# A change to a kernel

A Trainium2 kernel in Tile. Each change is traced through the code before it is run; then its result is given, and at the end why.

## The inputs

From the reference program:

~~~python
D_MODEL = 1024
BATCH = 1
SEQ = 2048
DEPTH = 2
N_A_LAYERS = DEPTH // 2
N_B_LAYERS = DEPTH - N_A_LAYERS
SSM_EXPAND = 2
D_INNER = SSM_EXPAND * D_MODEL
SSM_HEAD_DIM = 64
SSM_HEADS = D_INNER // SSM_HEAD_DIM
SSM_GROUPS = 4
SSM_STATE = 128
CONV_WIDTH = 4
CHUNK = 256
CONV_DIM = D_INNER + 2 * SSM_GROUPS * SSM_STATE
SSM_IN_DIM = D_INNER + CONV_DIM + SSM_HEADS
MLA_HEADS = 16
QK_NOPE = 64
QK_ROPE = 32
V_HEAD = 64
Q_LORA = 384
KV_LORA = 256
ROPE_BASE = 10000.0
Q_BLOCK = 128
MLA_IN_DIM = Q_LORA + MLA_HEADS * V_HEAD
EPS = 1e-6
kernel_name = "yoco_mamba2_mla_hybrid"
~~~

The reference program's inputs, by name, type and shape:

~~~text
x: float32 [1, 2048, 1024]
positions: int32 [1, 2048]
g_pre: float32 [2, 1024]
ssm_w_in: float32 [1, 1024, 5152]
ssm_conv_w: float32 [1, 4, 3072]
ssm_conv_b: float32 [1, 3072]
ssm_dt_bias: float32 [1, 32]
ssm_A_log: float32 [1, 32]
ssm_D: float32 [1, 32]
ssm_g_out: float32 [1, 2048]
ssm_w_out: float32 [1, 2048, 1024]
kv_g_in: float32 [1024]
kv_w_down: float32 [1024, 288]
kv_g_latent: float32 [256]
kv_w_up: float32 [256, 2048]
mla_w_in: float32 [1, 1024, 1408]
mla_g_q: float32 [1, 384]
mla_w_uq: float32 [1, 384, 1536]
mla_w_out: float32 [1, 1024, 1024]
g_final: float32 [1024]
~~~

## The kernel

This version passes the check below. Parts that the changes do not touch are left out, as marked.

~~~python
from contextlib import ExitStack, nullcontext
from itertools import zip_longest
import numpy as np
import concourse.bass as bass
import concourse.tile as tile
from concourse import mybir
from concourse._compat import with_exitstack
F32 = mybir.dt.float32
F32R = mybir.dt.float32r
BF16 = mybir.dt.bfloat16
F16 = mybir.dt.float16
I32 = mybir.dt.int32
AF = mybir.ActivationFunctionType
ALU = mybir.AluOpType
AX = mybir.AxisListType
PSUM = bass.MemoryType.PSUM
DRAM = bass.MemoryType.DRAM
P = 128
T = 2048
D = 1024
DI = 2048
G = 4
H = 32
NH = 16
EPS = 1e-6
TB = 512
NB = T // TB
KD = D // P
NEG = -1.0e30
WRAW = 5
WSP = 5
AHEAD = 10
UPS = (0, 1, 2, 3, 6, 4, 5)
SZ = 4
EV0 = ['big', 'Xp', 'big', 'Sp', 'wsp']
EV1 = ['big', 'yT', 'Xp', 'big', 'Sp']
HELD = 2
READY = 4
TURN = 2
MSCALE = 64.0
LN16 = 2.772588722239781
MAGIC = 12582912.0
XSCALE = 1024.0
CSCALE = 2048.0
TINY = 2.0 ** -100
TWO_PI = 6.283185307179586
PI_LO = 3.1415925
INV = [
# ... lines 49 to 53 left out
PACKED = (("ident", P), ("triu", P), ("mask", P), ("g0", KD), ("go", 16), ("cw", 96), ("cb", 24),
          ("g1", KD), ("gk", KD), ("gkl", 2), ("gqs", 3), ("inv", 1),
          ("dtb", H), ("ea", H), ("Dsk", H))
PACK = sum(n for _, n in PACKED)
C1, C2, C3 = 6.28125, 1.93500518798828125e-3, 3.01991598196e-7
class Net:
    def __init__(self, tc, a):
        self.tc, self.nc, self.a = tc, tc.nc, a
        self.n = 0
        self.late = ["y", "Xd", "st0", "st1", "y", "Xd", "st2", "st3"]
    def name(self, s):
        self.n += 1
        return f"{s}_{self.n}"
    def t(self, pool, tag, shape, dt=F32, bufs=None):
        return pool.tile(shape, dt, name=self.name(tag), tag=tag, bufs=bufs)
    def mm3(self, out, l_hi, l_lo, r_hi, r_lo, start, stop):
        mm = self.nc.tensor.matmul
        mm(out, l_hi, r_hi, start=start, stop=False)
        mm(out, l_hi, r_lo, start=False, stop=False)
        mm(out, l_lo, r_hi, start=False, stop=stop)
# ... lines 74 to 86 left out
    def split(self, hi, lo, src, scale=None):
        nc = self.nc
        if scale is None:
            nc.scalar.activation(hi, src, AF.Copy)
            nc.vector.tensor_tensor(lo, src, hi.bitcast(F32), ALU.subtract)
        else:
            nc.scalar.activation(hi, src, AF.Copy, scale=scale)
            nc.vector.scalar_tensor_tensor(lo, src, scale, hi.bitcast(F32), ALU.mult, ALU.subtract)
    def pair16(self, hi, lo, src, scale=1.0):
        self.nc.scalar.activation(hi, src, AF.Copy, scale=scale)
        self.nc.vector.scalar_tensor_tensor(lo, src, scale, hi, ALU.mult, ALU.subtract)
    def kept(self, d, k, made, last):
        if k not in made:
            with self.tc.high_priority(AHEAD):
                c = min(2, last - k)
                u = self.t(self.wp, "wsp", [P, c, 2, d.shape[3]], F16, bufs=WSP)
                self.nc.sync.dma_start(u, d[k:k + c].rearrange("k p s c -> p k s c"))
            for j in range(c):
                made[k + j] = u[:, j, 0], u[:, j, 1]
        return made[k]
    def kept_late(self, d):
        with self.tc.high_priority(AHEAD):
            tag = self.late[0]
            self.late = self.late[1:] + self.late[:1]
            u = self.t(self.sp, tag, [P, 2, TB], F16, bufs=1 if tag[:2] == "st" else 2)
            self.nc.sync.dma_start(u, d)
        return u[:, 0], u[:, 1]
# ... lines 114 to 127 left out
    def w_in(self, kind, g, k):
        w = self.a["ssm_w_in"][k * P:(k + 1) * P]
        if kind == 0:
            return w[:, DI + DI:DI + DI + 1024].rearrange("p (n q c) -> p n q c", n=2, q=G)[:, :, g, :]
        c0 = (2 - kind) * DI + g * 512
        return w[:, c0:c0 + 512]
    def scan(self, g, kinds, place, hold=False, early=0):
        nc = self.nc
        ss = self.t(self.sm, "ss", [P, 3, 4], bufs=2)
        todo = [(kind, i, 4 if kind == 0 else 2) for kind in kinds for i in range(2 if kind == 0 else 4)]
        def fetch(kind, i, per):
            x, n = place(kind), D // per
            for j in range(per):
                d = x[:, j * n:(j + 1) * n]
                nc.sync.dma_start(d.rearrange("p (n c) -> p n c", n=2) if kind == 0 else d,
                                  self.w_in(kind, g, per * i + j))
                if hold:
                    self.held[kind, g, per * i + j] = d
            return x
# ... lines 147 to 164 left out
    def settle(self):
        for d, u in self.owed:
            self.nc.sync.dma_start(d, u)
        self.owed = []
# ... lines 169 to 193 left out
    def rsqrt(self, pool, ms, n):
# ... lines 195 to 209 left out
        return y
    def rows_rms(self, tiles, junk, width):
        nc = self.nc
        ms = self.t(self.sm, "ms", [P, 4])
        for i, (x, j) in enumerate(zip(tiles, junk)):
            nc.scalar.activation(j, x, AF.Square, scale=float(width) ** -0.5,
                                 accum_out=ms[:, i:i + 1])
        return self.rsqrt(self.sm, ms[:, :len(tiles)], len(tiles))
    def transposed(self, tiles, k, tag="tr"):
        ps = self.t(self.pp, tag, [P, TB], bufs=4)
        for i, x in enumerate(tiles):
            self.nc.tensor.transpose(ps[:, i * P:(i + 1) * P], x[:, k * P:(k + 1) * P], self.ident)
        return ps
    def constants(self, cp):
        nc, a = self.nc, self.a
        self.pack = cp.tile([P, PACK], F32, name="pack")
        self.idb = cp.tile([P, P], BF16, name="idb")
        self.mk = cp.tile([P, P], BF16, name="mk")
        at = 0
        for name, n in PACKED:
            setattr(self, name, self.pack[:, at:at + n])
            at += n
    def layer_constants(self, cp):
# ... lines 233 to 237 left out
        self.ones_r = cp.tile([P, P], F32R, name="ones")
        self.ones = self.ones_r.bitcast(F32)
        nc.vector.memset(self.ones, 1.0)
        self.halo = cp.tile([P, 24, 3], F32, name="halo")
        nc.vector.memset(self.halo, 0.0)
        self.halfpi = cp.tile([P, 1], F32, name="halfpi")
        nc.vector.memset(self.halfpi, TWO_PI / 4)
        self.wdt = cp.tile([P, KD, 2, H], F16, name="wdt")
        self.up, self.down = (cp.tile([P, G, 3], F32, name=n) for n in ("up", "down"))
        self.half = cp.tile([P, G], F32, name="half")
        self.xdown = cp.tile([P, 1], F32, name="xdown")
        self.gou, self.wod = (cp.tile([P, n], F32, name=m) for m, n in (("gou", 16), ("wod", G)))
        self.ku = cp.tile([P, 1], F32, name="ku")
        self.gains = cp.tile([P, 2 * KD + 2 + 3 + 2], F32, name="gains")
        at = 0
# ... lines 253 to 255 left out
        self.mdown = cp.tile([P, 5], F32, name="mdown")
        self.kdown, self.qdown, self.ddown, self.gdown, self.ghalf = (self.mdown[:, i:i + 1] for i in range(5))
        self.dtdown = cp.tile([P, 1], F32, name="dtdown")
        ss = self.t(self.sm, "ss", [P, 3, 4], bufs=2)[:, 0, :2]
        junk = self.t(self.sp, "yt", [P, D], BF16, bufs=2)
# ... lines 261 to 274 left out
    def layers(self):
        with ExitStack() as ctx:
            tc = self.tc
            early = ExitStack()
            self.hh = early.enter_context(tc.tile_pool(name="hh", bufs=8, side="right"))
            self.wp = ctx.enter_context(tc.tile_pool(name="wp", bufs=4))
            self.sp = ctx.enter_context(tc.tile_pool(name="sp", bufs=2))
            cp = ctx.enter_context(tc.tile_pool(name="fc", bufs=1))
            self.fd = ctx.enter_context(tc.tile_pool(name="fd", bufs=2, space=DRAM))
            self.mamba(cp)
            self.mla(early)
    def mamba(self, cp):
# ... lines 287 to 292 left out
        self.held, self.owed = {}, []
        first = [self.t(self.sp, "big", [P, D], bufs=2) for _ in range(2)]
        first += [self.t(self.hh, "hs", [P, D], bufs=4) for _ in range(4)]
        first += [self.t(self.sp, "yT", [P, D], bufs=4) for _ in range(4)]
        def later(kind):
            return self.t(self.hh, "hx", [P, D], bufs=4)
        def together(*parts):
            for group in zip_longest(*parts):
                yield
        def beneath(part, *others):
            for _ in part:
                for other in others:
                    next(other, None)
                yield
        def behind(part, n):
            for _ in range(n):
                yield
            yield from part
# ... lines 311 to 317 left out
        def thinned(part, n):
            for m, _ in enumerate(part):
                yield
                if m % n == n - 1:
                    yield
# ... lines 323 to 363 left out
    def second_weights(self):
# ... lines 365 to 367 left out
        def make(todo):
            raws = []
            for m, (src, gain, d) in enumerate(todo):
# ... lines 371 to 380 left out
                yield
        def rows(w, k, c0, n):
            return w[k * P:(k + 1) * P, c0:c0 + n]
        w_in = a["mla_w_in"]
# ... lines 385 to 434 left out
    def second_powers(self):
        nc, v, a = self.nc, self.nc.vector, self.a
        ss, first = self.t(self.sm, "hs", [P, 53], bufs=1), (0, 4, 13, 21, 45)
        def rows(w, k, c0, n):
            return w[k * P:(k + 1) * P, c0:c0 + n]
        pieces = [(rows(a["kv_w_up"], k, c * TB, TB), self.gkl[:, k:k + 1], ((0, 0, TB),))
# ... lines 441 to 447 left out
        at, raws = list(first), []
# ... lines 449 to 481 left out
        for gain, made, i in ((self.gkl, self.gklu, 0), (self.gqs, self.gqu, 1), (self.gk, self.gku, 2),
                              (self.g1, self.g1u, 3)):
            v.tensor_scalar(made, gain, up[:, i:i + 1], None, ALU.mult)
        v.tensor_scalar(self.gklv, self.gkl, 16.0, None, ALU.mult)
        v.tensor_scalar(self.kdown, down[:, 0:1], self.ku, 1.0 / CSCALE, ALU.mult, ALU.mult)
# ... lines 487 to 490 left out
    def load_x(self, b, src, tag="hx"):
# ... lines 492 to 497 left out
        for c in range(parts):
            for i, x in enumerate(xs):
                v = x[:, c * D // parts:(c + 1) * D // parts]
                if parts > 1 and i == 3:
                    nc.scalar.activation(v, v, AF.Copy, scale=r[:, i:i + 1])
                else:
                    nc.vector.tensor_scalar(v, v, r[:, i:i + 1], None, ALU.mult)
    def prep(self, b, gain=None, tag="tr", each=4):
        xs = self.xn.pop(b)
        self.xT[b] = []
        for k in range(KD):
            ps = self.transposed(xs, k, tag)
            u = self.t(self.xq, "xT", [P, 2, TB], F16, bufs=8)
            self.pair16(u[:, 0, :], u[:, 1, :], ps, XSCALE if gain is None else gain[:, k:k + 1])
            self.xT[b].append(u)
            if k % each == each - 1:
                yield
    def xbc(self, b, g):
        nc, xT = self.nc, self.xT[b]
        outs = []
        for kind, chans, tag, bufs in ((0, [16 + g, 20 + g], "BC", 4), (1, [4 * g + j for j in range(4)], "xs", 8)):
            banks, made = [self.t(self.pp, "mm", [P, TB], bufs=4) for _ in chans], {}
            def weights(k):
                return self.wpair(b, kind, g, k, made)
            def product(bank, k, i, w, start, stop):
                s = slice(i * P, (i + 1) * P)
                self.mm3(bank, w[0][:, s], w[1][:, s], xT[k][:, 0, :], xT[k][:, 1, :], start, stop)
            def evacuate(bank, i):
                ch = chans[i]
                raw = self.t(self.sp, "craw", [P, TB + 3], bufs=3)
                nc.gpsimd.tensor_copy(raw[:, 0:3], self.halo[:, ch, :])
                nc.scalar.activation(raw[:, 3:], bank, AF.Copy, scale=self.down[:, g, kind:kind + 1])
                nc.gpsimd.tensor_copy(self.halo[:, ch, :], raw[:, TB:TB + 3])
                acc = self.t(self.sp, "cacc", [P, TB], bufs=2)
                wk = [self.cw[:, 4 * ch + k:4 * ch + k + 1] for k in range(4)]
# ... lines 533 to 537 left out
                nc.vector.scalar_tensor_tensor(o, o, 1.0, acc, ALU.add, ALU.mult)
                outs.append(o)
            yield from self.sweep(KD, banks, weights, product, evacuate)
        self.conv[b, g] = outs
    def zgate(self, b, g):
        nc, xT = self.nc, self.xT[b]
        banks, out, made = [self.t(self.pp, "mm", [P, TB], bufs=4) for _ in range(4)], [], {}
        def weights(k):
            return self.wpair(b, 2, g, k, made)
        def product(bank, k, i, w, start, stop):
            s = slice(i * P, (i + 1) * P)
            self.mm3(bank, xT[k][:, 0, s], xT[k][:, 1, s], *w, start, stop)
        def evacuate(bank, i):
            sz = self.t(self.sp, "sz", [P, TB], bufs=SZ)
            nc.scalar.activation(sz, bank, AF.Tanh, scale=self.half[:, g:g + 1])
            nc.vector.scalar_tensor_tensor(sz, sz, 1.0, bank, ALU.add, ALU.mult)
            out.append(sz)
        yield from self.sweep(KD, banks, weights, product, evacuate)
        self.sz[b, g] = out
    def rows_out(self, g, n, j):
        r0 = g * 512 + j * P
        return self.a["ssm_w_out"][r0:r0 + P, n * TB:(n + 1) * TB]
    def out_power(self, g):
# ... lines 561 to 563 left out
        for m, (n, j) in enumerate(pieces):
            while len(raws) < min(m + 2, 8):
                raws.append(self.t(self.wp, "wraw", [P, TB], bufs=WRAW))
                nc.sync.dma_start(raws[-1], self.rows_out(g, *pieces[len(raws) - 1]))
            nc.scalar.activation(self.t(self.sp, "yt", [P, D], BF16, bufs=2)[:, :TB], raws[m], AF.Square,
                                 scale=self.go[:, 4 * g + j:4 * g + j + 1], accum_out=ss[:, m:m + 1])
            yield
        tot, up = (self.t(self.sm, m, [P, 1], bufs=1) for m in ("wt", "wu"))
        v.tensor_reduce(tot, ss, AX.X, ALU.add)
        self.powers(tot, 1, up, self.wod[:, g:g + 1])
        v.tensor_scalar(self.gou[:, 4 * g:4 * g + 4], self.go[:, 4 * g:4 * g + 4], up, None, ALU.mult)
        v.tensor_scalar(self.wod[:, g:g + 1], self.wod[:, g:g + 1], 0.5, None, ALU.mult)
        yield
    def w_out(self, b, g, n, j, made):
        if j in made:
            return made.pop(j)
        nc = self.nc
        with self.tc.high_priority(AHEAD):
# ... lines 582 to 589 left out
            if b == 1:
# ... lines 591 to 594 left out
                for i in range(2):
                    self.pair16(u[:, i, 0], u[:, i, 1], raws[i], self.gou[:, 4 * g + j + i:4 * g + j + i + 1])
                self.owed.append((d, u))
            else:
                self.settle()
                nc.sync.dma_start(u, d)
        made[j + 1] = u[:, 1, 0], u[:, 1, 1]
        return u[:, 0, 0], u[:, 0, 1]
    def outp(self, b, g):
        nc, a, t0 = self.nc, self.a, b * TB
        if g == 0:
            self.hs[b] = [self.t(self.hh, "hs", [P, D], bufs=4) for _ in range(4)]
            for i in range(4):
                nc.sync.dma_start(self.hs[b][i], a["x"][t0 + i * P:t0 + (i + 1) * P, :])
        hs, yT, rr = self.hs[b], self.yT.pop((b, g)), self.rr.pop((b, g))
        for n in range(2):
            banks = [self.t(self.pp, "mm", [P, TB], bufs=4) for _ in range(4)]
            made = {}
            def weights(j):
                return self.w_out(b, g, n, j, made)
            def product(bank, j, i, w, start, stop):
                self.mm3(bank, yT[i][:, 0, j, :], yT[i][:, 1, j, :], *w, start, stop)
            def evacuate(bank, i):
                hv = hs[i][:, n * 512:(n + 1) * 512]
                nc.vector.scalar_tensor_tensor(hv, bank, rr[:, i:i + 1], hv, ALU.mult, ALU.add)
# ... lines 620 to 623 left out
    def steps(self, b):
# ... lines 625 to 639 left out
        def tmp(tag):
            return self.t(self.sp, tag, [P, P])
        def b4(x):
            return x.unsqueeze(1).to_broadcast([P, 4, H])
        def v4(x):
            return x.rearrange("p (c h) -> p c h", c=4)
        v.tensor_tensor(v4(raw), both[:, :, 0], b4(self.dtb), ALU.add)
        v.tensor_tensor(v4(raw), both[:, :, 1], v4(raw), ALU.add)
        v.scalar_tensor_tensor(e, raw, -1.0, raw, ALU.mult, ALU.max)
        nc.scalar.activation(e, e, AF.Exp, scale=-1.0)
        v.tensor_scalar(q, e, 2.0, None, ALU.add)
# ... lines 651 to 658 left out
        dt = tmp("d_dt")
        v.scalar_tensor_tensor(dt, raw, 0.0, p, ALU.max, ALU.add)
        v.tensor_tensor(v4(dA), v4(dt), b4(self.ea), ALU.mult)
        ps = self.t(self.pp, "tr", [P, TB], bufs=4)
        nc.tensor.matmul(ps[:, 0:P], self.triu, dA, start=True, stop=True)
        nc.tensor.matmul(ps[:, P:2 * P], self.ones, dA, start=True, stop=True)
        nc.tensor.matmul(ps[:, 2 * P:3 * P], dA, self.triu, start=True, stop=True)
        cum, ecum, dec, wend = tmp("d_cum"), tmp("d_ecum"), tmp("d_dec"), tmp("d_wend")
        nc.scalar.activation(cum, ps[:, 0:P], AF.Copy)
        nc.scalar.activation(ecum, cum, AF.Exp, scale=-1.0)
        nc.scalar.activation(dec, ps[:, P:2 * P], AF.Exp, scale=-1.0)
        v.tensor_tensor(wend, ps[:, P:2 * P], cum, ALU.subtract)
        nc.scalar.activation(wend, wend, AF.Exp, scale=-1.0)
        v.tensor_tensor(wend, wend, dt, ALU.mult)
        v.tensor_copy(cT, ps[:, 2 * P:3 * P])
        d = self.fd.tile([P, P], F32, name=self.name("cumT"), tag="cumT")
# ... lines 675 to 677 left out
    def ssd(self, b, g):
        nc, v, act = self.nc, self.nc.vector, self.nc.scalar.activation
        dt, cum, ecum, dec, wend, cumT = self.dtv[b]
        BT, CT, *xs = self.conv.pop((b, g))
        szs = self.sz.pop((b, g))
        ms, pw = (self.t(self.sm, n, [P, 4]) for n in ("ms", "pw"))
        self.yT[b, g] = []
        def v8(x):
            return x.rearrange("p (h d) -> p h d", h=8)
        def pair(tag, n, bufs):
            return self.t(self.sp, tag, [P, 2, n], F32R, bufs=bufs)
        def halves(u, x):
            act(u[:, 0], x, AF.Copy)
            nc.gpsimd.tensor_tensor(u[:, 1], x, u[:, 0].bitcast(F32), ALU.subtract)
            return u
        def turn(y):
            ps = self.t(self.pp, "tr", [P, TB], bufs=4)
            for j in range(4):
                nc.tensor.transpose(ps[:, j * P:(j + 1) * P], y[:, j * P:(j + 1) * P], self.ident)
            u = self.t(self.sp, "yT", [P, 2, 4, P], F16 if b else F32R, bufs=4)
            (self.pair16 if b else self.split)(u[:, 0], u[:, 1], ps.rearrange("p (j t) -> p j t", j=4))
            self.yT[b, g].append(u)
        ready = []
        if b:
            old = halves(pair("Sp", TB, 1), self.state[g])
        for c in range(4):
            s = slice(c * P, (c + 1) * P)
            h0 = c * H + g * 8
            def heads(x):
                return x[:, h0:h0 + 8].unsqueeze(2).to_broadcast([P, 8, 64])
            first = b == 0 and c == 0
            last = b == NB - 1 and c == 3
            def between():
                pi = self.t(self.pp, "tr", [P, TB], bufs=4)
                self.mm3(pi, Ct[:, 0], Ct[:, 1], old[:, 0], old[:, 1], True, True)
                t = self.t(self.sp, "yt", [P, TB], bufs=2)
                v.tensor_tensor(v8(t), v8(pi), heads(ecum), ALU.mult)
                return t
            E = self.t(self.sp, "big", [P, D], bufs=2).rearrange("p (h t) -> p h t", h=8)
# ... lines 717 to 719 left out
            nc.tensor.transpose(pb[:, 0:P], BT[:, s], self.ident)
            nc.tensor.matmul(pb[:, P:2 * P], BT[:, s], CT[:, s], start=True, stop=True)
            Bt = pair("Bt", P, 2)
            self.split(Bt[:, 0], Bt[:, 1], pb[:, 0:P])
            if not first:
                Ct = halves(pair("Ct", P, 2), CT[:, s])
            CB = self.t(self.sp, "CB", [P, P], bufs=2)
            v.tensor_tensor(CB, pb[:, P:2 * P], self.triu, ALU.mult)
            for h in range(8):
                v.tensor_scalar(E[:, h, :], E[:, h, :], cum[:, h0 + h:h0 + h + 1], 0.0, ALU.subtract, ALU.max)
            act(E, E, AF.Exp, scale=-1.0)
            v.tensor_tensor(E, E, CB.unsqueeze(1).to_broadcast([P, 8, P]), ALU.mult)
# ... lines 732 to 746 left out
            yield
            if b > 1 and c:
                yield
            inter = None
            if b and not first:
                inter = between()
            if ready:
                turn(ready.pop(0))
                if not b:
                    yield
            yi = self.t(self.pp, "tr", [P, TB], bufs=4)
            for h in range(8):
                hc = slice(h * 64, (h + 1) * 64)
                for t in (slice(0, 64), slice(64, P)):
                    nc.tensor.matmul(yi[t, hc], E[:, h, t], Xd[:, hc], start=True, stop=True)
            v.tensor_tensor(y, y, yi, ALU.add)
            if not first:
                v.tensor_tensor(y, y, between() if inter is None else inter, ALU.add)
            v.scalar_tensor_tensor(y, y, self.down[:, g, 2:3], szs[c], ALU.mult, ALU.mult)
            junk = self.t(self.sp, "yt", [P, TB], bufs=2)
            act(junk, y, AF.Square, scale=0.5 * 512.0 ** -0.5, accum_out=ms[:, c:c + 1])
            if b:
                e = self.t(self.sm, "pwe", [P, 1], I32)
# ... lines 770 to 772 left out
            yield
            if b == 1 and c:
                yield
            if not last:
                pst = self.t(self.pp, "tr", [P, TB], bufs=4)
                self.mm3(pst, Bt[:, 0], Bt[:, 1], Xp[:, 0], Xp[:, 1], True, True)
                if first:
                    st = self.state[g] = self.t(self.sp, f"st{g}", [P, TB], bufs=1)
# ... lines 781 to 789 left out
            yield
            ready.append(y)
        turn(ready.pop(0))
        yield
        r = self.rsqrt(self.sm, ms, 4)
# ... lines 795 to 801 left out
    def ev(self, dt=F32R):
        self.evs = self.evs[1:] + self.evs[:1]
        tag = self.evs[0]
        if tag == "wsp":
            return self.t(self.wp, tag, [P, 2, TB], dt, bufs=WSP)
        bufs = {"big": 2, "yT": 4}.get(tag, 1)
        return self.t(self.sp, tag, [P, 2, TB], dt, bufs=bufs)
    def mla(self, early):
        def go(part, n=99):
            for _ in range(n):
                if next(part, self) is self:
                    break
        for b in range(NB):
            last = b == NB - 1
            if not last:
                self.load_x(NB + b + 1, self.h_d[(b + 1) * TB:(b + 2) * TB], "hs" if b == 1 else "hx")
            tables = self.rope_tables(b)
# ... lines 819 to 827 left out
            for n in range(8):
                go(main, 1)
                go(up, 2)
                if n == 2 and b:
                    go(cq)
            go(main)
            go(cq)
            self.evs = EV1
            main = self.mla_gate(b, 1)
            after = iter(()) if last else self.prep(NB + b + 1, None, "mm", 1)
            for n in range(8):
                go(main, 1)
                go(up, 1)
                if not last:
                    go(after, 1)
                elif n == 2:
# ... lines 844 to 846 left out
            go(after)
            self.xT.pop(NB + b)
            if b == NB - 2:
                early.close()
                self.open_heads()
    def rope_tables(self, b):
# ... lines 853 to 859 left out
        v.tensor_scalar(k, ang, 1.0 / TWO_PI, MAGIC, ALU.mult, ALU.add)
        v.tensor_scalar(k, k, MAGIC, None, ALU.subtract)
        for c in (C1, C2, C3):
            v.scalar_tensor_tensor(ang, k, -c, ang, ALU.mult, ALU.add)
        v.tensor_scalar(ang, ang, PI_LO, -PI_LO, ALU.min, ALU.max)
        cos = self.t(self.sp, "sz", [P, TB], bufs=4)
        v.scalar_tensor_tensor(cos, ang, -1.0, ang, ALU.mult, ALU.max)
        nc.scalar.activation(cos, cos, AF.Sin, scale=-1.0, bias=self.halfpi)
        nc.scalar.activation(ang, ang, AF.Sin)
        return cos, ang
    def rope(self, p1, p2, cos, sin, d1, d2, n, t0, scale=1.0):
        nc, v = self.nc, self.nc.vector
        for pa, fa, pb, fb, op, d in ((p1, cos, p2, sin, ALU.subtract, d1), (p1, sin, p2, cos, ALU.add, d2)):
            x = self.t(self.sp, "cacc", [P, TB], bufs=2)
            y = self.t(self.sp, "craw", [P, TB], bufs=3)
            v.tensor_tensor(x[:n], pa[:n], fa[:n], ALU.mult)
            v.tensor_tensor(y[:n], pb[:n], fb[:n], ALU.mult)
            v.tensor_tensor(x[:n], x[:n], y[:n], op)
            u = self.ev(F16)
            self.pair16(u[:n, 0, :], u[:n, 1, :], x[:n], scale)
            nc.gpsimd.dma_start(d[:, :, t0:t0 + TB], u[:n])
    def token_gemm(self, xT, w, width, tag):
        banks = [self.t(self.pp, tag, [P, TB], bufs=4) for _ in range(4)]
        for k in range(KD):
            u = w(k)
            for i in range(4):
                s = slice(i * P, (i + 1) * P)
                self.mm3(banks[i][:, :width], xT[k][:, 0, s], xT[k][:, 1, s],
                         u[0][:, :width], u[1][:, :width], k == 0, k == KD - 1)
        return banks
    def latent(self, banks, width, total, down):
        nc = self.nc
        raw = [self.t(self.sp, "xs", [P, TB], bufs=8) for _ in range(4)]
        for i in range(4):
            nc.scalar.activation(raw[i][:, :total], banks[i][:, :total], AF.Copy, scale=down)
        nrm = [x[:, :width] for x in raw]
        r = self.rows_rms(nrm, [self.t(self.sp, "yt", [P, D], BF16, bufs=2)[:, :width] for _ in raw], width)
        for i in range(4):
            nc.vector.tensor_scalar(nrm[i], nrm[i], r[:, i:i + 1], None, ALU.mult)
        return nrm, raw
    def turned(self, nrm, scale, tag):
        out = []
        for k in range(nrm[0].shape[1] // P):
            ps = self.transposed(nrm, k)
            u = self.t(self.sp, tag, [P, 2, TB], F16, bufs=4)
            self.pair16(u[:, 0], u[:, 1], ps, scale)
            out.append((u[:, 0], u[:, 1]))
        return out
    def mla_kv_down(self, b, tables):
        nc, made = self.nc, {}
        banks = self.token_gemm(self.xT[NB + b], lambda k: self.kept(self.wd_d, k, made, KD), 288, "mm")
        nrm, raw = self.latent(banks, 256, 288, self.ddown)
        yield
        self.cT = self.turned(nrm, CSCALE, "BC")
        pk = []
        for j in range(2):
            ps = self.t(self.pp, "tr", [P, TB], bufs=4)
            for i in range(4):
                nc.tensor.transpose(ps[0:16, i * P:(i + 1) * P], raw[i][:, 256 + 16 * j:272 + 16 * j], self.ident)
            pk.append(ps)
        self.rope(pk[0], pk[1], *tables, self.kr_d[0:16], self.kr_d[16:32], 16, b * TB, self.ku[:16])
    def mla_cq(self, b):
        made = {}
        banks = self.token_gemm(self.xT[NB + b], lambda k: self.kept(self.wq_d, k, made, KD), 384, "tr")
        nrm, _ = self.latent(banks, 384, 384, self.gdown)
        yield
        self.qT += self.turned(nrm, XSCALE, "yT")
    def mla_gate(self, b, n):
        nc, v, xT, t0, made = self.nc, self.nc.vector, self.xT[NB + b], b * TB, {}
        banks = [self.t(self.pp, "mm" if n == 0 else "tr", [P, TB], bufs=4) for _ in range(4)]
        def weights(k):
            return self.kept_late(self.wg_d[n][k]) if b + n else self.kept(self.wg_d[n], k, made, KD)
        def product(bank, k, i, w, start, stop):
            s = slice(i * P, (i + 1) * P)
            self.mm3(bank, w[0][:, s], w[1][:, s], xT[k][:, 0, :], xT[k][:, 1, :], start, stop)
        def evacuate(bank, i):
            sz = self.t(self.sp, "xs", [P, TB], bufs=8)
            nc.scalar.activation(sz, bank, AF.Tanh, scale=self.ghalf)
            v.scalar_tensor_tensor(sz, sz, 1.0, bank, ALU.add, ALU.mult)
            r0 = n * 512 + i * P
            (nc.sync if b == NB - 1 else nc.gpsimd).dma_start(self.gate_d[r0:r0 + P, t0:t0 + TB], sz)
        yield from self.sweep(KD, banks, weights, product, evacuate)
    def mla_up(self, b, tables):
        nc, cT, t0 = self.nc, self.cT, b * TB
        def bank(tag):
            return self.t(self.pp, tag, [P, TB], bufs=4)
        def chan(xT, u, i, tag):
            ps, s = bank(tag), slice(i * P, (i + 1) * P)
            for k, x in enumerate(xT):
                self.mm3(ps, u[k][0][:, s], u[k][1][:, s], x[0], x[1], k == 0, k == len(xT) - 1)
            return ps
        def out(ps, d, scale):
            u = self.ev(F16)
            self.pair16(u[:, 0, :], u[:, 1, :], ps, scale)
            nc.gpsimd.dma_start(d[:, :, t0:t0 + TB], u)
        def groups():
            for n in UPS:
                made, nk = {}, 2 if n < 4 else 3
                yield n, [self.kept(self.wu_d[n], k, made, nk) for k in range(nk)]
        todo = groups()
        ahead = next(todo)
        while ahead:
            (n, w), ahead = ahead, next(todo, None)
            qT = self.qT
            for i in range(2 if n == 6 else 4):
# ... lines 965 to 967 left out
                elif n < 4:
# ... lines 969 to 973 left out
                    self.pair16(uv[:, :, 1, :], uv[:, :, 0, :], ps.rearrange("p (h d) -> p h d", h=8), 2.0 ** -15)
                    c0 = (n - 2) * 1024
                    nc.gpsimd.dma_start(self.v_d[t0 + i * P:t0 + (i + 1) * P, c0:c0 + 1024], u)
                elif n < 6:
                    out(chan(qT, w, i, "mm"), self.qn_d[r0:r0 + P], self.qdown)
                else:
                    self.rope(chan(qT, w, i, "mm"), chan(qT, w, i + 2, "mm"), *tables, self.q1_d[i * P:(i + 1) * P],
                              self.q2_d[i * P:(i + 1) * P], P, t0, self.qdown)
                yield
    def open_heads(self):
        nc = self.nc
        self.tail = ExitStack()
        self.hp = self.tail.enter_context(
            self.tc.tile_pool(name="hp", bufs=2, side="right", reuse_waits="tile"))
        kv = [self.t(self.hp, f"K{i}", [P, 4 * T], F16, bufs=1) for i in range(2)]
        self.keys = [u[0:98, 0:2 * T].rearrange("p (s t) -> p s t", s=2) for u in kv]
        self.vals = [u[:, 2 * T:2 * T + T // P * 130].rearrange("p (k d) -> p k d", d=130) for u in kv]
        self.quer = {}
        for i in range(2):
            nc.gpsimd.memset(self.keys[i][96:98, 0, :], MSCALE)
            nc.gpsimd.memset(self.vals[i][:, :, 128:130], 2.0 ** -14)
        self.load_k(0, 0, NB - 1)
    def load_vq(self):
        self.load_k(0, NB - 1, NB)
        self.load_q(0, 0)
        self.load_v(0)
        self.load_q(0, 1)
    def load_k(self, h, lo, hi):
        nc, ts, K = self.nc, slice(lo * TB, hi * TB), self.keys[h % 2]
        nc.sync.dma_start(K[0:64, :, ts], self.kn_d[h * 64:(h + 1) * 64, :, ts])
        nc.sync.dma_start(K[64:96, :, ts], self.kr_d[:, :, ts])
    def load_v(self, h):
        V = self.vals[h % 2]
        self.nc.sync.dma_start(V[:, :, 0:128], self.v_d[:, h * P:(h + 1) * P].rearrange("(k p) d -> p k d", p=P))
    def load_q(self, h, n):
        nc, ts = self.nc, slice(n * TB, (n + 1) * TB)
        Q = self.quer[h, n] = self.t(self.xq, "xT", [98, 2, TB], F16, bufs=8)
        nc.sync.dma_start(Q[0:64], self.qn_d[h * 64:(h + 1) * 64, :, ts])
        nc.sync.dma_start(Q[64:80], self.q1_d[h * 16:(h + 1) * 16, :, ts])
        nc.sync.dma_start(Q[80:96], self.q2_d[h * 16:(h + 1) * 16, :, ts])
    def load_wo(self, k):
        raw = self.t(self.wo, "wr", [P, 2, TB], bufs=4)
        self.nc.sync.dma_start(raw.rearrange("p n c -> p (n c)"), self.a["mla_w_out"][k * P:(k + 1) * P, :])
        self.wraw.append(raw)
    def attention(self):
        with ExitStack() as ctx:
            self.wo = self.tail.enter_context(self.tc.tile_pool(name="wo", bufs=1, side="right", reuse_waits="tile"))
            self.wraw = []
            sp = ctx.enter_context(self.tc.tile_pool(name="asp", bufs=2, reuse_waits="tile"))
            self.ap = ctx.enter_context(self.tc.tile_pool(name="ap", bufs=2, space=PSUM, reuse_waits="tile"))
            with self.tc.manual_schedule(engines={mybir.EngineType.PE}):
                self.heads(sp)
    def heads(self, sp):
        nc, v, act, mm = self.nc, self.nc.vector, self.nc.scalar.activation, self.nc.tensor.matmul
        keys, vals, quer = self.keys, self.vals, self.quer
        turned = [self.t(sp, f"nm{i}", [P, 32], F16, bufs=1) for i in range(2)]
        for u in turned:
            nc.gpsimd.memset(u, 0.0)
        def cuts(kv):
            first = kv if kv <= 2 * TB else TB if kv <= 3 * TB else 2 * TB
            return [(0, first)] + ([(first, kv - first)] if kv > first else [])
        jobs = [(h, qb) for h in range(NH) for qb in range(NB)]
        chunks, ends, cols = [], [], [0]
        for n, (h, qb) in enumerate(jobs):
            for j in range(4):
                parts = cuts(qb * TB + (j + 1) * P)
                for i, (c0, w) in enumerate(parts):
                    chunks.append((n, j, i, c0, w, i == len(parts) - 1))
                    cols.append(cols[-1] + w)
            ends.append(len(chunks))
        duos = [(n, kb) for n, (h, qb) in enumerate(jobs) for kb in range(0, 4 * qb + 4, 2)]
        due = [cols[ends[duos[min(i + READY, len(duos) - 1)][0]]] for i in range(len(duos))]
        for i in range(len(duos) - 2, -1, -1):
            due[i] = max(due[i], due[i + 1] - (3 * TB if i < 20 else 2 * TB))
        peak, outs, pairs = {}, {}, {}
        def bank():
            return self.t(self.ap, "s", [P, 2, TB], bufs=3)
        def maxima(n, j, i, c0, w, last):
            h, qb = jobs[n]
            if (j, i) == (0, 0):
                peak[n] = self.t(sp, "mx", [P, 4, 2], bufs=3)
                if n + 2 < len(jobs):
                    self.load_q(*jobs[n + 2])
            Q, K, qs = quer[h, qb], keys[h % 2], slice(j * P, (j + 1) * P)
            s = bank().rearrange("p a b -> p (a b)")
            for at in range(0, w, TB):
                c = min(TB, w - at)
                diag = last and at + c == w
                mm(s[:, at:at + c], Q[0:96, 0, qs], K[0:96, 0, c0 + at:c0 + at + c], start=True, stop=not diag)
                if diag:
                    mm(s[:, w - P:w], self.idb, self.mk, start=False, stop=True)
            v.tensor_reduce(peak[n][:, j, i:i + 1], s[:, :w], AX.X, ALU.max)
            if last and j == 3:
                m = peak.pop(n)
                if i:
                    x = self.t(sp, "m", [P, 4], bufs=2)
                    v.tensor_tensor(x, m[:, :, 0], m[:, :, 1], ALU.max)
                else:
                    x = m[:, :, 0]
                e = self.t(sp, "me", [P, 4], bufs=2)
                v.tensor_scalar(e, x, -1.0 / MSCALE, LN16 / MSCALE, ALU.mult, ALU.add)
                u = turned[n % 2]
                v.tensor_copy(u[:, 0:4], e)
                v.tensor_tensor(u[:, 4:8], e, u[:, 0:4], ALU.subtract)
                r = self.t(sp, "rT", [P, 32], F16, bufs=2)
                v.transpose(r, u)
                nc.sync.dma_start(self.m_d[n], r)
                rows = self.m_d[n].rearrange("(g r) q -> r g q", r=32)
                for k in range(2):
                    nc.sync.dma_start(quer[h, qb][96 + k:97 + k, 0, :].rearrange("p (j g q) -> p j g q", j=4, q=32),
                                      rows[4 * k:4 * k + 4].unsqueeze(0))
        def scores(n, kb):
            h, qb = jobs[n]
            Q, K, s = quer[h, qb], keys[h % 2], bank()
            ja, jb = max(kb - 4 * qb, 0), max(kb + 1 - 4 * qb, 0)
            at, end = ja * P, 2 * TB - jb * P
            for b, j in enumerate((ja, jb)):
                ks, c = slice((kb + b) * P, (kb + b + 1) * P), slice(j * P, TB)
                o = s[:, 1, 0:TB - j * P] if b else s[:, 0, c]
                mm(o, K[0:98, 0, ks], Q[0:98, 0, c], start=True, stop=False)
                mm(o, K[0:96, 0, ks], Q[0:96, 1, c], start=False, stop=False)
                mm(o, K[0:96, 1, ks], Q[0:96, 0, c], start=False, stop=kb < 4 * qb)
                if kb >= 4 * qb:
                    mm(o[:, 0:P], self.mk, self.idb, start=False, stop=True)
            s = s.rearrange("p a b -> p (a b)")[:, at:end]
            x = self.t(sp, "x", [P, 2 * TB], bufs=3)
            act(x[:, at:end], s, AF.Exp)
            u = self.t(sp, "PTs", [P, 2, 2 * TB], F16, bufs=HELD + 2)
            act(u[:, 0, at:end], x[:, at:end], AF.Copy)
            v.tensor_tensor(u[:, 1, at:TB], x[:, at:TB], u[:, 0, at:TB], ALU.subtract)
            nc.gpsimd.tensor_tensor(u[:, 1, TB:end], x[:, TB:end], u[:, 0, TB:end], ALU.subtract)
            return u
        def values(n, kb, u):
            h, qb = jobs[n]
            V = vals[h % 2]
            if kb == 0:
                outs[n] = self.t(self.ap, "o", [P, 4, P], bufs=2)
            for b in range(2):
                k = kb + b
                jj = max(k - 4 * qb, 0)
                for j in range(jj, 4):
                    o = outs[n][:, j]
                    at = TB + (j - jj) * P if b else j * P
                    hi, lo = u[:, 0, at:at + P], u[:, 1, at:at + P]
                    mm(o[:, 0:64], hi, V[:, k, 0:64], start=k == 0 and j == 0, stop=False, skip_group_check=True)
                    mm(o[:, 0:65], hi, V[:, k, 64:129], start=False, stop=False, skip_group_check=True)
                    mm(o[:, 0:65], lo, V[:, k, 64:129], start=False, stop=k == 4 * qb + j, skip_group_check=True)
            if kb == 4 * qb + 2:
                finish(n)
            if kb == 4 * NB - 2 and h + 2 < NH:
                self.load_k(h + 2, 0, NB)
                self.load_v(h + 2)
        def finish(n):
            h, qb = jobs[n]
            O = outs.pop(n)
            ri = self.t(sp, "ri", [P, 4], bufs=2)
            v.reciprocal(ri, O[:, :, 64])
            if (h // 2, qb) not in pairs:
                pairs[h // 2, qb] = self.t(sp, "Op", [P, 4, 2, 64], bufs=6)
            v.tensor_tensor(pairs[h // 2, qb][:, :, h % 2, :], O[:, :, 0:64],
                            ri.unsqueeze(2).to_broadcast([P, 4, 64]), ALU.mult)
            if h % 2:
                later.append((step[0] + TURN, lambda: store(h, qb)))
        def store(h, qb):
            op = pairs.pop((h // 2, qb))
            ps = bank()[:, 0]
            for j in range(4):
                nc.tensor.transpose(ps[:, j * P:(j + 1) * P], op[:, j].rearrange("p h d -> p (h d)"), self.ident)
            o = self.t(sp, "Os", [P, TB], bufs=2)
            act(o, ps, AF.Copy)
            r0 = (h // 2) * P
            done = nc.sync.dma_start(self.o_d[r0:r0 + P, qb * TB:(qb + 1) * TB], o)
            if h == NH - 3:
                with self.tc.issue_after(done.ins):
                    self.load_wo(qb)
        step, later, held, made = [0], [], [], 0
        self.load_k(1, 0, NB)
        self.load_v(1)
        def waiting():
            for at, f in list(later):
                if at <= step[0]:
                    later.remove((at, f))
                    f()
        for i, (n, kb) in enumerate(duos):
            step[0] = i
            while cols[made] < due[i]:
                maxima(*chunks[made])
                made += 1
            waiting()
            held.append((n, kb, scores(n, kb)))
            if len(held) > HELD:
                values(*held.pop(0))
        while held:
            step[0] += 1
            values(*held.pop(0))
            waiting()
        while later:
            step[0] += 1
            waiting()
    def back(self):
        nc, a, v, hp = self.nc, self.a, self.nc.vector, self.hp
        with ExitStack() as ctx:
            sp = ctx.enter_context(self.tc.tile_pool(name="bsp", bufs=2, reuse_waits="tile"))
            self.sp = sp
            us = self.t(self.sm, "us", [P, KD])
            nc.sync.dma_start(us, self.us_d.rearrange("(k p) -> p k", p=P))
            W = []
            def weights(k):
                if 2 <= k < 6:
                    W.append(self.t(self.wo, "W", [P, 2, 2, TB], F32R, bufs=4))
                elif k % 2 == 0:
                    pair = self.t(hp, f"K{k // 6}", [P, 2, 2, 2, TB], F32R, bufs=1)
                    W.extend((pair[:, 0], pair[:, 1]))
                hi, lo = W[k][:, :, 0], W[k][:, :, 1]
                nc.scalar.activation(hi, self.wraw[k], AF.Copy)
                nc.gpsimd.tensor_tensor(lo, self.wraw[k], hi.bitcast(F32), ALU.subtract)
                if k + 4 < KD:
                    self.load_wo(k + 4)
            def gated(b, k):
                early = b == 0 and k < 2
                ts, rows = slice(b * TB, (b + 1) * TB), slice(k * P, (k + 1) * P)
                if early:
                    s = self.t(self.xq, "xT", [P, 2, TB], bufs=8)
                else:
                    s = self.t(sp, "os", [P, 2, TB], bufs=3)
                o, gt = s[:, 0], s[:, 1]
                nc.sync.dma_start(o, self.o_d[rows, ts])
                nc.sync.dma_start(gt, self.gate_d[rows, ts])
                v.scalar_tensor_tensor(o, o, us[:, k:k + 1], gt, ALU.mult, ALU.mult)
                u = self.t(self.xq, "xT", [P, 2, TB], F32R, bufs=8) if early else \
                    self.t(sp, "oT", [P, 2, TB], F32R, bufs=9)
                self.split(u[:, 0, :], u[:, 1, :], o)
                return u
            def bank(n):
                return self.t(self.pp, ("mm", "tr")[n], [P, TB], bufs=4)
            def products(ps, u, k, i, n):
                s = slice(i * P, (i + 1) * P)
                self.mm3(ps, u[:, 0, s], u[:, 1, s], W[k][:, n, 0], W[k][:, n, 1], k == 0, k == KD - 1)
            def residual(h, ps, n):
                hv = h[:, n * 512:(n + 1) * 512]
                v.tensor_tensor(hv, hv, ps, ALU.add)
            def final(b, tiles, at):
                r = self.rows_rms(tiles, [self.t(sp, "junk", [P, D], BF16, bufs=2) for _ in tiles], D)
                for i, h in enumerate(tiles):
                    r0 = b * TB + (at + i) * P
                    v.scalar_tensor_tensor(h, h, r[:, i:i + 1], gf, ALU.mult, ALU.mult)
                    nc.sync.dma_start(a["out"][r0:r0 + P, :], h)
            def rows(b):
                hs = [self.t(sp, "h", [P, D], bufs=5) for _ in range(4)]
                for i in range(4):
                    r0 = b * TB + i * P
                    nc.sync.dma_start(hs[i], self.h_d[r0:r0 + P, :])
                return hs
            banks = {(n, i): bank(n) for n in range(2) for i in range(4)}
            for k in range(KD):
# ... lines 1229 to 1233 left out
                if k == 2:
                    gf = sp.tile([P, D], F32, name="gf")
# ... lines 1236 to 1255 left out
            for i, h in enumerate(hs):
                ms = self.t(sp, "ms", [P, 2], bufs=2)
                for n in range(2):
# ... lines 1259 to 1261 left out
                    residual(h, ps, n)
                    nc.scalar.activation(self.t(sp, "junk", [P, D], BF16, bufs=2)[:, :512], hv, AF.Square,
                                         scale=float(D) ** -0.5, accum_out=ms[:, n:n + 1])
                    if n == 0:
                        v.tensor_tensor(hv, hv, gf[:, :512], ALU.mult)
# ... lines 1267 to 1273 left out
    def run(self):
        tc = self.tc
        with ExitStack() as whole:
            cp = whole.enter_context(tc.tile_pool(name="const", bufs=1))
            dp = whole.enter_context(tc.tile_pool(name="dram", bufs=1, space=DRAM))
            banks = ExitStack()
            self.pp = banks.enter_context(tc.tile_pool(name="pp", bufs=4, space=PSUM, reuse_waits="tile"))
            self.sm = whole.enter_context(tc.tile_pool(name="sm", bufs=4))
            self.constants(cp)
            self.h_d = dp.tile([T, D], F32, name="h_d")
            self.gate_d = dp.tile([D, T], F32, name="gate_d")
            self.o_d = dp.tile([D, T], F32, name="o_d")
            self.m_d = dp.tile([NH * NB, P, 32], F16, name="m_d")
            self.qn_d = dp.tile([1024, 2, T], F16, name="qn_d")
            self.q1_d = dp.tile([256, 2, T], F16, name="q1_d")
            self.q2_d = dp.tile([256, 2, T], F16, name="q2_d")
            self.kn_d = dp.tile([1024, 2, T], F16, name="kn_d")
            self.kr_d = dp.tile([32, 2, T], F16, name="kr_d")
            self.v_d = dp.tile([T, 2048], F16, name="v_d")
            self.wd_d = dp.tile([KD, P, 2, 288], F16, name="wd_d")
            self.wq_d = dp.tile([KD, P, 2, 384], F16, name="wq_d")
            self.wg_d = [dp.tile([KD, P, 2, TB], F16, name=f"wg{n}_d") for n in range(2)]
            self.wu_d = [dp.tile([2 if n < 4 else 3, P, 2, TB], F16, name=f"wu{n}_d") for n in range(7)]
            self.us_d = dp.tile([1024], F32, name="us_d")
            self.wi_d = [dp.tile([G, KD // 2, P, 2, 2, n], F16, name=f"wi{i}_d") for i, n in enumerate((256, 512, 512))]
            self.wo_d = dp.tile([G, 2, 2, P, 2, 2, TB], F16, name="wo_d")
            self.xq = whole.enter_context(tc.tile_pool(name="xq", bufs=8, side="right"))
# ... lines 1301 to 1303 left out
            self.pp = banks.enter_context(tc.tile_pool(name="pe", bufs=4, space=PSUM, reuse_waits="tile"))
# ... lines 1305 to 1307 left out
def layout(x, positions, g_pre, ssm_w_in, ssm_conv_w, ssm_conv_b, ssm_dt_bias, ssm_A_log, ssm_D,
           ssm_g_out, ssm_w_out, kv_g_in, kv_w_down, kv_g_latent, kv_w_up, mla_w_in, mla_g_q,
           mla_w_uq, mla_w_out, g_final):
    def cols(v):
        return np.asarray(v).reshape(-1, P).T
# ... lines 1313 to 1315 left out
    pack = {
# ... lines 1317 to 1319 left out
        "inv": np.tile(np.array(INV, np.float32), P // 16)[:, None],
# ... lines 1321 to 1323 left out
        "dtb": np.tile(np.asarray(ssm_dt_bias), (P, 1)), "ea": np.tile(np.asarray(ssm_A_log), (P, 1)),
        "Dsk": np.tile(np.asarray(ssm_D), (P, 1)),
# ... lines 1326 to 1338 left out
def kernel(**inputs):
    import concourse.bacc as bacc
    from concourse.bass_utils import run_bass_kernel_spmd
    arrays = layout(**inputs)
    nc = bacc.Bacc("TRN2", target_bir_lowering=False, num_devices=1)
    aps = {}
    for k, v in arrays.items():
        aps[k] = nc.dram_tensor(f"in_{k}_dram", v.shape, mybir.dt.from_np(v.dtype), kind="ExternalInput").ap()
    aps["out"] = nc.dram_tensor("out_0_dram", (T, D), F32, kind="ExternalOutput").ap()
# ... lines 1348 to 1352 left out
~~~

## The check

Each version is built for the chip and then run in the instruction-level simulator with its race detector on. The run must end, and the outputs must be finite and agree with the reference within bounds. A version can fail by a data race, a semaphore race, a deadlock, NaN or inf, wrong values, a read of memory that it has not written, or a refusal by the build. The simulator fills memory that was never written with NaN and refuses most reads of bytes that still belong to an earlier tile. Tile gives a tile its slot at its first write; tiles of one tag take their slots in the order in which the code first writes them, while other ready work may be reordered; a deadlock over slots is found when the kernel is built.

## Change 1, to the kernel above

~~~diff
--- before.py
+++ after.py
@@ -1029,6 +1029,9 @@
         turned = [self.t(sp, f"nm{i}", [P, 32], F16, bufs=1) for i in range(2)]
         for u in turned:
             nc.gpsimd.memset(u, 0.0)
+        fence = self.t(sp, "fence", [P, 2 * TB], BF16, bufs=1)
+        nc.gpsimd.memset(fence[:, :2 * TB - P], 0.0)
+        nc.gpsimd.tensor_copy(fence[:, 2 * TB - P:], self.mk)
         def cuts(kv):
             first = kv if kv <= 2 * TB else TB if kv <= 3 * TB else 2 * TB
             return [(0, first)] + ([(first, kv - first)] if kv > first else [])
@@ -1058,11 +1061,13 @@
             s = bank().rearrange("p a b -> p (a b)")
             for at in range(0, w, TB):
                 c = min(TB, w - at)
-                diag = last and at + c == w
-                mm(s[:, at:at + c], Q[0:96, 0, qs], K[0:96, 0, c0 + at:c0 + at + c], start=True, stop=not diag)
-                if diag:
-                    mm(s[:, w - P:w], self.idb, self.mk, start=False, stop=True)
-            v.tensor_reduce(peak[n][:, j, i:i + 1], s[:, :w], AX.X, ALU.max)
+                mm(s[:, at:at + c], Q[0:96, 0, qs], K[0:96, 0, c0 + at:c0 + at + c], start=True, stop=True)
+            if last:
+                junk = self.t(sp, "junk", [P, 2 * TB], BF16, bufs=1)
+                v.tensor_tensor_reduce(junk[:, :w], s[:, :w], fence[:, 2 * TB - w:], 1.0, -3.0e38, ALU.add, ALU.max,
+                                       accum_out=peak[n][:, j, i:i + 1])
+            else:
+                v.tensor_reduce(peak[n][:, j, i:i + 1], s[:, :w], AX.X, ALU.max)
             if last and j == 3:
                 m = peak.pop(n)
                 if i:
@@ -1092,17 +1097,24 @@
                 o = s[:, 1, 0:TB - j * P] if b else s[:, 0, c]
                 mm(o, K[0:98, 0, ks], Q[0:98, 0, c], start=True, stop=False)
                 mm(o, K[0:96, 0, ks], Q[0:96, 1, c], start=False, stop=False)
-                mm(o, K[0:96, 1, ks], Q[0:96, 0, c], start=False, stop=kb < 4 * qb)
-                if kb >= 4 * qb:
-                    mm(o[:, 0:P], self.mk, self.idb, start=False, stop=True)
+                mm(o, K[0:96, 1, ks], Q[0:96, 0, c], start=False, stop=True)
             s = s.rearrange("p a b -> p (a b)")[:, at:end]
             x = self.t(sp, "x", [P, 2 * TB], bufs=3)
             act(x[:, at:end], s, AF.Exp)
             u = self.t(sp, "PTs", [P, 2, 2 * TB], F16, bufs=HELD + 2)
             act(u[:, 0, at:end], x[:, at:end], AF.Copy)
-            v.tensor_tensor(u[:, 1, at:TB], x[:, at:TB], u[:, 0, at:TB], ALU.subtract)
-            nc.gpsimd.tensor_tensor(u[:, 1, TB:end], x[:, TB:end], u[:, 0, TB:end], ALU.subtract)
-            return u
+            return u, x, at, end
+        def lows(n, kb, u, x, at, end):
+            if kb >= 4 * jobs[n][1]:
+                v.tensor_tensor(u[:, 1, at:end], x[:, at:end], u[:, 0, at:end], ALU.subtract)
+                width = TB - at
+                for k in range(2):
+                    edge = u[:, k, at:at + 2 * width].rearrange("p (b q) -> p b q", b=2)[:, :, 0:P]
+                    nc.gpsimd.affine_select(edge, edge, [[0, 2], [1, P]], ALU.is_ge, 0.0, base=0,
+                                            channel_multiplier=-1)
+                return
+            for engine, a, b in ((nc.gpsimd if kb % 4 else v, at, TB), (nc.gpsimd, TB, end)):
+                engine.tensor_tensor(u[:, 1, a:b], x[:, a:b], u[:, 0, a:b], ALU.subtract)
         def values(n, kb, u):
             h, qb = jobs[n]
             V = vals[h % 2]
@@ -1146,7 +1158,7 @@
             if h == NH - 3:
                 with self.tc.issue_after(done.ins):
                     self.load_wo(qb)
-        step, later, held, made = [0], [], [], 0
+        step, later, held, fresh, made = [0], [], [], [], 0
         self.load_k(1, 0, NB)
         self.load_v(1)
         def waiting():
@@ -1160,9 +1172,14 @@
                 maxima(*chunks[made])
                 made += 1
             waiting()
-            held.append((n, kb, scores(n, kb)))
+            if fresh:
+                lows(*fresh.pop())
+            made_now = scores(n, kb)
+            fresh.append((n, kb, *made_now))
+            held.append((n, kb, made_now[0]))
             if len(held) > HELD:
                 values(*held.pop(0))
+        lows(*fresh.pop())
         while held:
             step[0] += 1
             values(*held.pop(0))
~~~

### Trace

1. The hunks in order:
- `heads` adds `fence` [P, 1024] BF16 in `asp` (bufs=1), with columns 0..895 zero and 896..1023 copied from `self.mk`.
- `maxima` drops the mask matmul. A last chunk now goes through `tensor_tensor_reduce` into new tag `junk` [P, 1024] BF16 (bufs=1), with `accum_out` into `peak[n]`. Other chunks keep `tensor_reduce`.
- `scores` drops the mask matmul, closes the group on the third product, and returns `u, x, at, end` without the low half.
- `lows` is new: it writes `u[:, 1]` and, for diagonal pairs, zeroes the lower triangle (keys after the query) of both halves with two `affine_select` calls.
- A `fresh` list delays `lows` by one step, with a final call before the drain.

2. Does every byte of `fence` have a writer before its reader? The memset covers 0..895 and the copy covers 896..1023. `self.mk` is [P, P] BF16 and was already a matmul operand, so it is filled by lines left out. Both writes run on GpSimd from and to SBUF, which is legal. Tile orders the Vector reads after both.

3. Does the fence line up with the diagonal? A chunk of width w reads `fence[:, 1024 - w:]`, whose last 128 columns are mk.
- First job, j=0: kv=128, so w=128 and only mk is read.
- qb=2, j=0: kv=1152 gives cuts (0,512) and (512,640). The second is last and reads fence 384..1023, with mk on chunk columns 512..639, keys 1024..1151, the diagonal block.
- qb=3, j=3: kv=2048 gives (0,1024) and (1024,1024). The last reads the full fence.
- The greatest w is 1024, so no slice starts below zero.

The old line added `idb.T @ mk` = mk at `s[:, w - P:w]`: same place, same orientation.

4. Is the new Vector instruction legal? Its tensor inputs are `s` in PSUM fp32 and `fence` in SBUF. The Trainium skill's PSUM page allows at most one PSUM tensor input, and there is one. The output is SBUF. The accumulator is one fp32 column per partition, and the running op is max from -3.0e38, below any masked sum near -1e30. BF16 rounding touches only `junk`, which nobody reads. The printed code does not show the builder's argument order for this call; the ten operands form a consistent scale, scalar, op0, op1 list. Some uncertainty about the builder remains.

5. Are all `peak[n]` columns written? For one-part rows, i=0 is last and writes column 0. For two-part rows, i=0 uses `tensor_reduce` and i=1 the new call. Within a job the part count is constant: qb=0 and 1 have kv ≤ 1024 (one part), and qb=2 and 3 have kv > 1024 (two). The final `if i` choice therefore reads only written columns.

6. Are the accumulation groups whole? In `maxima` each 512-column piece is one matmul with start and stop. In `scores` the first product starts and the third stops, on the same columns; the two key blocks lie in separate banks of the [P, 2, TB] tile. Vector and Scalar readers still depend on the last matmul through Tile.

7. Does `scores` leave the low half covered? For a diagonal pair, `lows` writes `at:end` on Vector. With ja=0: at=0, end=1024-128=896. With ja=2: at=256, end=1024-384=640. An off-diagonal pair has at=0, end=1024, split at TB=512 between engines. `x[:, at:end]` and `u[:, 0, at:end]` were written in `scores` over those same ranges. GpSimd touches only `x` and `u`, both SBUF.

8. Does `edge` hit the two triangles? ja=0: width 512, view 0..1023 split into 512 and 512, first 128 of each: 0..127 and 512..639. ja=2: width 256, view 256..767 split at 512, giving 256..383 and 512..639. The diagonal for block b=0 starts at `at`, and for b=1 at column TB. Both match, and the second ends at or below `end`, so no unwritten byte is read.

9. Is the kept side right? Partitions are keys and columns are queries. The affine value is q - p for both b, because the step over b is 0. `is_ge` keeps q >= p and puts 0.0 elsewhere, so keys after the query vanish. The removed `mk.T @ idb` masked the same side. Both k=0 and k=1 are treated, so both halves are zero there.

10. Can unmasked future keys overflow? The row maximum covers causal keys only, and x = 16·exp(s - max). F16 passes its limit of 65504 only when a future score exceeds the causal maximum by about 8.3. Score scale depends on weights whose lines are left out. If it did happen, the high half would be inf and the low half -inf, both inside the triangle. `affine_select` replaces a value rather than multiplying it, so neither reaches `values`. The remaining risk is only a check on intermediate infinities.

11. Is `lows` always ahead of `values`? Step 0: scores 0. Step 1: lows 0, scores 1. Step 2: lows 1, scores 2, then held length 3 releases values 0. In general values i-2 follows lows i-2 by one step. At the end the loop leaves one fresh entry; its `lows` precedes the drain, where the last two pairs are read. `held` carries three items per entry and `fresh` six, matching the signatures.

12. Can the slots deadlock? `PTs` has 4: at step i, u_i is first written while u_{i-1} and u_{i-2} wait, and u_{i-4} was consumed at step i-2. `x` has 3: x_{i-3} is last read by lows at step i-2. Score banks have 3, and the release of one taken in `scores` needs Exp only, not `lows`. `junk` is one slot written solely by Vector. PE order is fixed by code, and no PE instruction needs a later one: values i-2 needs GpSimd work whose inputs come from scores i-2.

13. Are neighbouring accesses ordered? For a diagonal pair Scalar writes `u[:, 0]`, Vector writes `u[:, 1]`, then GpSimd rewrites parts of both in place, then PE reads. All are tile accesses inside Tile, which generates the semaphores. The GpSimd rewrite keeps each partition in its own core. SBUF growth is 2 KiB for `fence` plus 2 KiB for `junk`; the attention pools hold roughly 112 KiB on the right and 50 KiB in `asp`, with a few KiB of constants, well under the 208 KiB that the skill's SBUF page gives as usable.

14. Weighing: no fault was found. The riskiest new access is the in-place `affine_select` on `edge`, closed by the split at `at` and TB in step 8 and by the order in step 11. The residual doubts are builder acceptance of `tensor_tensor_reduce` and `affine_select` with these operands, and overflow before selection. The forecast is that the version passes.

Verdict before the run: it passes the check (chance of passing: 77 in 100).

### Result

The version produced NaN or inf.

~~~text
NonfiniteError: dt.float32@s_4038_21758_set:[[1024, 128], [1, 896]]_acted has 140 nonfinite elements, 0.1220703125%
~~~

## Trying a fix

Step 10 found it. The message names score bank `s_4038` after an activation: 128 by 896 is the `at:end` of a `ja` = 0 diagonal pair, and 140 results are nonfinite, already in fp32 `Exp`. A bound on both triangles must precede `Exp`; selection afterwards is too late.

~~~diff
--- before.py
+++ after.py
@@ -1099,5 +1099,9 @@
                 mm(o, K[0:96, 0, ks], Q[0:96, 1, c], start=False, stop=False)
                 mm(o, K[0:96, 1, ks], Q[0:96, 0, c], start=False, stop=True)
-            s = s.rearrange("p a b -> p (a b)")[:, at:end]
+            s = s.rearrange("p a b -> p (a b)")
+            if kb >= 4 * qb:
+                edge = s[:, at:2 * TB - at].rearrange("p (b q) -> p b q", b=2)[:, :, 0:P]
+                v.tensor_scalar(edge, edge, 11.0, None, ALU.min)
+            s = s[:, at:end]
             x = self.t(sp, "x", [P, 2 * TB], bufs=3)
             act(x[:, at:end], s, AF.Exp)
~~~

The minimum bounds every future score at 11, and exp(11) is about 59874, finite in fp32 and below the F16 limit of 65504. Causal scores sit near ln 16 or lower, so they stay. `lows` still zeroes the triangles. The Vector write to PSUM is fp32, follows closed groups and adds no tile or space. The remaining risk is a later fault that the stop hid, such as `affine_select` giving wrong values. Passing is likely. Chance of passing: 84 in 100.

The patched version passed the check.

The run confirms that a bound on the two triangles before `Exp` cures the fault, and that the select and the fence stand as built; the patched version was not run on a chip. For diagonal pairs, `Exp` now waits for a Vector write to two 128-column blocks of the score tile. Restoring the mask product in `scores` would be another way, and would take back that part of the change. Step 10 had named only the F16 limit, not fp32.

## Why change 1 failed

The rule is the check's: the outputs must be finite, and a version can fail by NaN or inf, here in the result of an activation on the way. Before the change, `mm(o[:, 0:P], self.mk, self.idb, start=False, stop=True)` added the mask to the future scores. The lines that fill `self.mk` are left out; with the value of `NEG = -1.0e30`, those scores are about -1e30 and `Exp` gives 0. The row maximum covers causal keys only, and with ln 16 in the exponent a future score about 86 above it passes the fp32 limit near 88.7.

Chip harm is unclear and not run: if the select replaces values, the outputs may be finite. In that case the bound changes only values that the select replaces anyway.

The trace in hindsight. Step 10 asked the right question, "Can unmasked future keys overflow?", and then set it aside: "The remaining risk is only a check on intermediate infinities." That check was part of the stated failure outcomes. The step computed only the F16 margin (8.3) and never the fp32 margin of about 86 for the Exp output. A query early in its sequence has few causal keys in its maximum, while up to 127 future keys of the block went through Exp unbounded.

The same step said the low half would be -inf. That holds where `x` is finite and only F16 overflows; where `x` is inf, inf - inf gives NaN.

Step 4 counted "ten operands"; the call has eight arguments. Step 7 said that an off-diagonal pair is split at `TB` between engines. That holds only where `kb % 4` is 0; where it is 2, `nc.gpsimd if kb % 4 else v` gives GpSimd both parts. Step 14 called the in-place `affine_select` the riskiest access and left the overflow as a residual doubt. The patched version keeps that select as it was and passes.

To carry over. When a causal mask is moved from before an exponential to after it, while the subtracted maximum still covers only the causal keys, check the bound on the masked scores in every intermediate dtype, because a later select does not undo an inf that a check has already seen.
